# A change to a kernel

A Trainium2 kernel in raw Bass. Each change is traced through the code before it is run; then its result is given, and at the end why.

## The inputs

From the reference program:

~~~python
D_MODEL = 1024
BATCH = 1
SEQ = 256
DEPTH = 1
C_CONV = D_MODEL
K_CONV = 31
HEAD_DIM = 64
N_HEADS = D_MODEL // HEAD_DIM
N_KV_HEADS = N_HEADS // 8
GROUP = N_HEADS // N_KV_HEADS
WINDOW = 128
Q_BLOCK = 128
N_EXPERTS = 32
TOP_K = 4
D_FF = D_MODEL
SWIGLU_LIMIT = 7.0
SWIGLU_ALPHA = 1.702
MOE_BLOCK = 128
EPS = 1e-5
N_GLU = 2 * C_CONV
N_Q = N_HEADS * HEAD_DIM
N_KV = N_KV_HEADS * HEAD_DIM
N_GATE = 2 * D_MODEL
N_IN = N_GLU + N_Q + 2 * N_KV + N_GATE
kernel_name = "hybrid_conformer_swa_sink_alibi_moe"
_drawn_inputs = setup_inputs
def setup_inputs(seed: int = 0) -> dict:
    key = jax.random.key(seed)
    ks = jax.random.split(key, 26)
    f = jnp.float32
    nrm = lambda k, shape, s: jax.random.normal(k, shape, f) * s
    D, F, E = D_MODEL, D_FF, N_EXPERTS
    return {
        "x": nrm(ks[0], (BATCH, SEQ, D), 1.0),
        "g_mix": 1.0 + nrm(ks[1], (D,), 0.05),
        "w_in": nrm(ks[2], (D, N_IN), D ** -0.5),
        "b_in": nrm(ks[3], (N_IN,), 0.02),
        "conv_w": nrm(ks[4], (K_CONV, C_CONV), K_CONV ** -0.5),
        "conv_b": nrm(ks[5], (C_CONV,), 0.02),
        "conv_ln_g": 1.0 + nrm(ks[6], (C_CONV,), 0.05),
        "conv_ln_b": nrm(ks[7], (C_CONV,), 0.02),
        "w_conv_out": nrm(ks[8], (C_CONV, D), C_CONV ** -0.5),
        "b_conv_out": nrm(ks[9], (D,), 0.02),
        "attn_sinks": nrm(ks[10], (N_HEADS,), 0.5),
        "w_attn_out": nrm(ks[11], (N_Q, D), N_Q ** -0.5),
        "b_attn_out": nrm(ks[12], (D,), 0.02),
        "w_out": nrm(ks[13], (D, D), D ** -0.5),
        "g_ffn": 1.0 + nrm(ks[14], (D,), 0.05),
        "w_router": nrm(ks[15], (D, E), D ** -0.5),
        "b_router": nrm(ks[16], (E,), 0.01),
        "w_gate": nrm(ks[17], (E, D, F), D ** -0.5),
        "b_gate": nrm(ks[18], (E, F), 0.02),
        "w_up": nrm(ks[19], (E, D, F), D ** -0.5),
        "b_up": nrm(ks[20], (E, F), 0.02),
        "w_down": nrm(ks[21], (E, F, D), F ** -0.5),
        "b_down": nrm(ks[22], (E, D), 0.02),
        "g_final": 1.0 + nrm(ks[23], (D,), 0.05),
    }
def setup_inputs(seed=0):
    import zlib
    import numpy as np
    out = dict(_drawn_inputs(seed))
    spreads = {}
    factors = {'conv_ln_b': 3.074, 'b_gate': 6.501, 'b_up': 8.0, 'b_down': 6.139}
    for name, (base, spread) in spreads.items():
        noise = np.random.default_rng([zlib.crc32(name.encode()), seed]).standard_normal(out[name].shape)
        drawn = base * np.exp(spread * noise) if base else spread * noise
        out[name] = __import__('jax').numpy.asarray(drawn.astype(out[name].dtype))
    for name, factor in factors.items():
        out[name] = (out[name] * factor).astype(out[name].dtype)
    return out
~~~

## The kernel

This version passes the check below. Parts that the changes do not touch are left out, as marked.

~~~python
import concourse.bass as bass
from concourse import mybir
from contextlib import ExitStack
P = 128
D = 1024
T = 256
TT = T // P
C = D // P
KTAPS = 31
HD = 64
NH = 16
NE = 32
TOPK = 4
CAP = 64
EPS = 1e-5
PARTS = 3
LIMIT = 7.0
# ... lines 18 to 26 left out
NBLK = NE + EXTRA
# ... lines 28 to 34 left out
IN_COLS = GLU_COLS + [N_GLU + COLS * i for i in range((N_Q + N_KV + 2 * D) // COLS)]
NZ = len(IN_COLS)
N_GLUP = len(GLU_COLS)
N_QP = N_Q // COLS
KV_PIECE = N_GLUP + N_QP
GATE0 = KV_PIECE + 1
NO = D // COLS
NW = D // (P * KPP)
CONV0 = NZ
# ... lines 44 to 46 left out
EROWS = 4
EPIECE = EROWS * D
EW = D // (P * EROWS)
MROWS = EW * EROWS
MATRIX = EW * EPIECE
MPE = 3 * EW
# ... lines 53 to 57 left out
LEAD = MPE - 2 * EW
# ... lines 59 to 90 left out
def build(nc, t_in, out):
# ... lines 92 to 96 left out
    with ctx:
        def sb(name, shape, dt=f32):
            return ctx.enter_context(nc.sbuf_tensor(name, shape, dt))
        def sem(name):
            return ctx.enter_context(nc.semaphore(name))
# ... lines 102 to 123 left out
        hT = part(HT0, C, T)
# ... lines 125 to 142 left out
        cwrows = rows_d[0:KTAPS, :]
# ... lines 144 to 146 left out
        ones_h = sb("ones_bf16", [P, P], bf16)
        scales = sb("x_scales", [P, TT, P])
        before = scales[:, 0, 0:P // 2].bitcast(bf16)
# ... lines 150 to 153 left out
        xT, actT = sb("x_columns", [P, 4, 2, CAP])[:], sb("act_columns", [P, 4, 2, CAP])[:]
        yb, xg = sb("y_block", [P, 512])[:], sb("x_block", [P, 512])[:]
        gmin, hidden = sb("gate_clipped", [P, 512])[:], sb("hidden", [P, 512])[:]
        sel, selw = sb("select", [P, TT, CAP])[:], sb("select_weighted", [P, TT, 2 * CAP])[:]
# ... lines 158 to 175 left out
        ehot = sb("expert_onehot", [PARTS * NE, NBLK + 1])
        epart = sb("expert_of_partition", [PARTS * NE, 1])
        bsel = sb("bias_selector", [PARTS * NE, CAP], bf16)
# ... lines 179 to 181 left out
        def over(t, off, *dims):
            flat = t[:]
            if len(t.shape) == 3:
                flat = flat.rearrange("p a b -> p (a b)")
            if len(t.shape) == 4:
                flat = flat.rearrange("p a b c -> p (a b c)")
# ... lines 188 to 190 left out
            ap = flat[:, off:off + n]
# ... lines 192 to 196 left out
        wrt = over(gmin, 0, C, NE)
        ident4, brt, vecs = over(yb, T, NE), over(yb, T + NE, NE), over(yb, T + 2 * NE, VROWS)
        cen = cv
# ... lines 200 to 203 left out
        logit_parts = over(actT, 0, TT, P)
        logits, marked, le = over(hidden, 0, TT, LW), over(hidden, 80, TT, LW), over(hidden, 160, TT, NE)
        first_half = xg.rearrange("p (c s) -> p c s", c=C)
        cnt = over(gmin, 256, NE)
        flag = sb("flags", [P, PASSES - 1, NE])
        wT = yb[PARTS * NE:P, 0:T]
        sig = xg
        uclip = hidden
        bdown = rows_d[PARTS * NE:P, :]
        bgate, bup = bias_h[:, 0:D], bias_h[:, D:2 * D]
        bias_rest = over(xh, 0, 2 * D)[0:PARTS * NE, :]
# ... lines 215 to 220 left out
        pos, blockno, eids, zero96, enum = (part(FURTHER0 + 96, 96), part(FURTHER0 + 192, EXTRA),
                                            part(FURTHER0 + 208, EXTRA), part(FURTHER0 + 224, 96),
                                            part(FURTHER0 + 320, NE))
# ... lines 224 to 229 stand in the diff
        LOGIT_PARTS = [bank[4][:, T + t * P:T + (t + 1) * P] for t in range(TT)]
        RANKS = [bank[3][:, 0:NE], bank[4][:, NE:2 * NE]]
        COUNTS = bank[4][:, 2 * NE:3 * NE]
        FIRST_COLUMNS = [[bank[6][:, c * CAP:(c + 1) * CAP] for c in range(C)],
                         [bank[(5, 7)[c // 4]][:, c % 4 * CAP:(c % 4 + 1) * CAP] for c in range(C)]]
# ... lines 235 to 239 left out
        bgu_loaded, bdown_loaded, gfin_loaded, out_stored = sem("bgu_loaded"), sem("bdown_loaded"), sem("gfin_loaded"), sem("out_stored")
# ... lines 241 to 245 left out
        piece_done = sem("piece_done")
        squares_new, ss_sum, stds_new, rstd_new = sem("squares_new"), sem("ss_sum"), sem("stds_new"), sem("rstd_new")
        consts, gmix_loaded, cw_loaded, s_upper = sem("consts"), sem("gmix_loaded"), sem("cw_loaded"), sem("s_upper")
        bq_ready = sem("bq_ready")
        parts_done, parts_out, ident4_ready = sem("parts_done"), sem("parts_out"), sem("ident4_ready")
        bias_cut, bias_left = sem("bias_cut"), sem("bias_left")
# ... lines 252 to 264 left out
        s_masked, p_ready = sem("s_masked"), sem("p_ready")
        ln_cen, ln_z, silu_ready, sums_ready = sem("ln_cen"), sem("ln_z"), sem("silu_ready"), sem("sums_ready")
# ... lines 267 to 272 stand in the diff
                                                                sem("weights_ready"), sem("wT_out"))
        le_exp, rstd_ready, cnt_out = sem("le_exp"), sem("rstd_ready"), sem("cnt_out")
        n_ready, ov_ready, ov_step = sem("n_ready"), sem("ov_ready"), sem("ov_step")
        sel_ready, gathered, xg_out, xT_done, xT_ready = sem("sel_ready"), sem("gathered"), sem("xg_out"), sem("xT_done"), sem("xT_ready")
        selw_ready, swT_done, swT_out = sem("selw_ready"), sem("swT_done"), sem("swT_out")
        gmin_ready, sig_ready, act_steps, act_ready = sem("gmin_ready"), sem("sig_ready"), sem("act_steps"), sem("act_ready")
        actT_done, actT_out, yb_out = sem("actT_done"), sem("actT_out"), sem("yb_out")
# ... lines 280 to 286 left out
        def in_rows(flat):
            return flat.rearrange("q (p k) -> q p k", k=MROWS)
        def by_eights(flat):
            return flat.rearrange("q (k p) -> q p k", k=MROWS)
        def arrived(eng, n, later=0):
            eng.wait_ge(slot_full[n % SLOTS], 16 * (n // SLOTS + 1) + 16 * later)
        def matrix_rows(n):
            pair = n % PAIRS if n < NM else FURTHER_PAIRS[n - NM]
            return pairs[pair].rearrange("p (k n) -> p k n", k=MROWS)
        block = ctx.enter_context(nc.Block())
        @block.sync
        def _(sp):
            for t in range(TT):
                sp.dma_start(x[:, t, :], t_in["x"][0, t * P:(t + 1) * P, :]).then_inc(x_loaded[t], 16)
            sp.dma_start(vrows[0:C, :], t_in["g_mix"].rearrange("(c p) -> c p", p=P)).then_inc(gmix_loaded, 16)
            def fetch(n, dst, src):
                if n >= SLOTS:
                    sp.wait_ge(piece_done, n - SLOTS + 1)
                sp.dma_start(dst, src).then_inc(slot_full[n % SLOTS], 16)
            w_in = t_in["w_in"].rearrange("(c p) n -> p c n", p=P)
            for n, col in enumerate(IN_COLS):
                fetch(n, by_cols(n), w_in[:, :, col:col + COLS])
            for first, name in ((CONV0, "w_conv_out"), (ATTN0, "w_attn_out")):
                w = t_in[name].rearrange("(c p) n -> p c n", p=P)
                for i in range(NO):
                    fetch(first + i, by_cols(first + i), w[:, :, COLS * i:COLS * (i + 1)])
            w = t_in["w_out"].rearrange("(i k p) n -> i p k n", p=P, k=KPP)
            for i in range(NW):
                fetch(WOUT0 + i, by_rows(WOUT0 + i), w[i])
            def load(n, lo, hi, full, e, j):
                rows = t_in[("w_gate", "w_up", "w_down")[j]].rearrange("e (p k) n -> e p k n", k=MROWS)
                if isinstance(e, int):
                    src = rows[e, :, lo:hi, :].rearrange("p k n -> p (k n)")
                else:
                    src = rows[bass.ds(e, 1), :, lo:hi, :].rearrange("a p k n -> p (a k n)")
# ... lines 322 to 325 left out
            def refill(n, lo, hi):
# ... lines 327 to 329 left out
                else:
                    sp.wait_ge(piece_done, FRONT + EW * was + (hi + EROWS - 1) // EROWS)
                load(n, lo, hi, rows_full[n % PAIRS, lo], *matrix_source(n))
            sp.wait_ge(piece_done, NZ)
            first_rows(0, 0, silu_ready, 2)
            first_rows(0, 4, s_masked, 4)
            first_rows(4, 4, piece_done, CONV0 + 2)
            first_rows(1, 0, piece_done, CONV0 + 4)
            first_rows(5, 4, piece_done, CONV0 + 4)
# ... lines 339 to 355 left out
            with sp.Fori(LOOP0, (WHOLES[-1] + 1) // PAIRS) as cycle:
                for i in range(PAIRS):
                    b, j = divmod(i + 1, 3)
                    sp.wait_ge(piece_done, cycle * (PAIRS * EW) + (FRONT + EW * (i - PAIRS) + EW))
# ... lines 360 to 363 left out
            sp.wait_ge(piece_done, FRONT + EW * (NM - 3))
            sp.dma_start(gfin, t_in["g_final"].partition_broadcast(P)).then_inc(gfin_loaded, 16)
            sp.wait_ge(n_ready, 1)
            n_blocks = sp.value_load(nblk_i[0:1, 0:1], min_val=NE, max_val=NBLK)
            with sp.If(NE < n_blocks):
                sp.wait_ge(ov_ready, 1)
                sp.wait_ge(piece_done, FRONT + NE * MPE)
                with sp.Fori(NE, NBLK) as b:
                    with sp.If(b < n_blocks):
                        e = sp.value_load(eid_i[0:1, bass.ds(b - NE, 1)], min_val=0, max_val=NE - 1)
                        for j in range(3):
                            for half in range(EW):
                                sp.wait_ge(piece_done, b * MPE + (FRONT + EW * j + half - MPE + 1))
# ... lines 377 to 387 left out
        def _(pool):
# ... lines 389 to 400 left out
            step(pool.memset(ones_h[:], 1.0))
# ... lines 402 to 410 left out
            step(pool.iota(iota[:], pattern=[[0, 2], [1, CAP]], base=1, channel_multiplier=0,
# ... lines 412 to 417 left out
            step(pool.memset(ehot[:], 0.0))
            for rows in (slice(0, NE), slice(NE, 2 * NE), slice(2 * NE, 3 * NE)):
                step(pool.affine_select(out=ehot[rows, 0:NE], in_=ehot[rows, 0:NE], compare_op=ALU.not_equal, fill=1.0,
                                        base=0, pattern=[[-1, NE]], channel_multiplier=1))
            pool.dma_start(sinks, t_in["attn_sinks"].partition_broadcast(P)).then_inc(small_loaded, 16)
            pool.dma_start(brt[:], t_in["b_router"].partition_broadcast(P)).then_inc(small_loaded, 16)
            pool.dma_start(geights[:], t_in["g_ffn"].rearrange("(p k) -> p k", k=MROWS)).then_inc(geights_loaded, 16)
            pool.wait_ge(u_zero, 1)
            for i in range(N_GLUP // 2):
                pool.wait_ge(z_out, 2 * i + 2)
                pool.tensor_tensor(u[:, 2 * i:2 * i + 2, KTAPS - 1:], u[:, 2 * i:2 * i + 2, KTAPS - 1:],
                                   sigb[:, i % 2], ALU.mult).then_inc(u_ready, 1)
            pool.wait_ge(cwT, 1)
            for i, name in enumerate(("b_gate", "b_up")):
                for k in range(PARTS):
                    pool.dma_start(bias_rest[k * NE:(k + 1) * NE, i * D:(i + 1) * D], t_in[name]).then_inc(bgu_loaded, 16)
            pool.dma_start(bdown, t_in["b_down"]).then_inc(bdown_loaded, 16)
        @block.scalar
        def _(act):
            act.preload_act_table(ACT.Sqrt)
            act.wait_ge(consts, 3)
            for t in range(TT):
                act.wait_ge(x_loaded[t], 16)
                act.activation(xh[:, t, :], x[:, t, :], ACT.Square, accum_out=ss[:, 0, t:t + 1]).then_inc(squares, 1)
                act.wait_ge(squares, t + 1)
                act.activation(std[:, 0, t:t + 1], ss[:, 0, t:t + 1], ACT.Sqrt, scale=1.0 / D, bias=eps[:, 0:1]).then_inc(stds, 1)
# ... lines 444 to 453 stand in the diff
                act.wait_ge(piece_done, n + 1)
                for j in range(2):
                    last = act.activation(dst[j], bank[n % 3][:, j * T:(j + 1) * T], func,
                                          bias=vec("b_in", IN_COLS[n] // P + j))
                return last.then_inc(z_out, 1)
            for i in range(N_GLUP // 2):
# ... lines 460 to 462 left out
                act.wait_ge(piece_done, 2 * i + 2)
                for j in range(2):
                    last = act.activation(sigb[:, i % 2, j, :], bank[(2 * i + 1) % 3][:, j * T:(j + 1) * T], ACT.Sigmoid,
                                          bias=vec("b_in", IN_COLS[2 * i + 1] // P + j))
                last.then_inc(z_out, 1)
            act.wait_ge(bq_ready, 1)
            for i in range(N_QP):
                act.wait_ge(piece_done, N_GLUP + i + 1)
                for j in range(2):
                    c = 2 * i + j
                    last = act.activation(qT[:, c, :], bank[(N_GLUP + i) % 3][:, j * T:(j + 1) * T], ACT.Identity,
                                          scale=qscale[:, c:c + 1], bias=bq[:, c:c + 1])
                last.then_inc(z_out, 1)
            act.wait_ge(piece_done, KV_PIECE + 1)
            for g in range(2):
                rows = slice(g * HD, (g + 1) * HD)
                act.activation(kpad[rows, g, :], bank[KV_PIECE % 3][rows, 0:T], ACT.Identity,
                               bias=vec("b_in", IN_COLS[KV_PIECE] // P, rows))
            act.activation(vT[:], bank[KV_PIECE % 3][:, T:2 * T], ACT.Identity,
                           bias=vec("b_in", IN_COLS[KV_PIECE] // P + 1)).then_inc(z_out, 1)
# ... lines 483 to 485 left out
            def gate_piece(i):
                evacuate(GATE0 + i, [gates[:, 2 * i + j, :] for j in range(2)])
# ... lines 488 to 499 left out
            def exponentials(q):
                act.wait_ge(s_masked, q + 1)
                for j in range(4):
                    for n, (lo, hi) in enumerate(((0, P), (P, 3 * P))):
                        act.activation(sc[:, q % 2, j, lo:hi], sc[:, q % 2, j, lo:hi], ACT.Exp, scale=SCALE,
                                       bias=sneg[:, q % 2, n, j:j + 1], accum_out=ssum[:, q % 2, n, j:j + 1])
# ... lines 506 to 512 left out
            act.activation(sq, cen[:], ACT.Square).then_inc(ln_sq, 1)
# ... lines 514 to 517 left out
            act.activation(ln_stds, bank[3][:, 0:T], ACT.Sqrt, scale=1.0 / D, bias=eps[:, 0:1]).then_inc(ln_std, 1)
# ... lines 519 to 522 left out
            for c in range(C):
                if c % 4 == 0:
                    act.wait_ge(ln_z, c // 4 + 1)
                act.activation(sq[:, c, :], cen[:, c, :], ACT.Sigmoid, scale=vec("conv_ln_g", c),
                               bias=vec("conv_ln_b", c)).then_inc(ln_sig, 1)
# ... lines 528 to 538 left out
            act.wait_ge(bgu_loaded, 32 * PARTS)
            act.activation(bias_h, bias_rest, ACT.Copy).then_inc(bias_cut, 1)
            for k in range(1, PARTS):
# ... lines 542 to 545 left out
                last.then_inc(bias_cut, 1)
            act.preload_act_table(ACT.Sqrt)
            act.wait_ge(bias_cut, PARTS)
# ... lines 549 to 555 left out
            def new_std(t):
                act.wait_ge(ss_sum, t + 1)
                act.activation(std[:, 1, t:t + 1], ss[:, 1, t:t + 1], ACT.Sqrt, scale=1.0 / D,
                               bias=eps[:, 0:1]).then_inc(stds_new, 1)
# ... lines 560 to 578 left out
            def copy_y(done):
                act.wait_ge(piece_done, done)
                act.activation(yb, DN[:], ACT.Copy).then_inc(yb_out, 1)
            def moe_block(b, then_gather=True, y_before=True, y_after=False):
                act.wait_ge(gmin_ready, b + 1)
                act.activation(sig, gmin, ACT.Sigmoid, scale=ALPHA).then_inc(sig_ready, 1)
                if not then_gather:
                    act.preload_act_table(ACT.Sqrt)
                if then_gather:
                    act.wait_ge(act_steps, 2 * b + 1)
                    copy_xg(b + 1)
                if y_before:
                    copy_y(b * MPE + (FRONT - LEAD + MPE) if then_gather else FRONT + EW * (NM - 2))
                act.wait_ge(actT_done, b + 1)
                act.activation(actT, A[:].rearrange("p (k h s) -> p k h s", k=4, h=2), ACT.Copy).then_inc(actT_out, 1)
                act.wait_ge(swT_done, b + 2)
                act.activation(swT, B[:, 0:T].rearrange("p (t s) -> p t s", t=TT), ACT.Copy).then_inc(swT_out, 1)
                if y_after:
                    copy_y(b * MPE + (FRONT + MPE))
# ... lines 598 to 611 left out
            def square(t, h):
# ... lines 613 to 615 left out
                act.activation((gmin, hidden)[h], Y[t][h][:], ACT.Square, accum_out=ss[:, 2 + h, t:t + 1]).then_inc(squares, 1)
            def y_std(t):
                act.wait_ge(squares_dve, t + 1)
                act.wait_ge(squares, TT + 2 * t + 2)
                act.activation(std[:, 0, t:t + 1], ss[:, 3, t:t + 1], ACT.Sqrt, scale=1.0 / D,
                               bias=ss[:, 1, t:t + 1]).then_inc(stds, 1)
# ... lines 622 to 631 left out
        def _(dv):
# ... lines 633 to 638 left out
            for t in range(TT):
                dv.wait_ge(stds, t + 1)
                step(dv.reciprocal(rstd[:, 0, t:t + 1], std[:, 0, t:t + 1]))
                dv.tensor_scalar(diag[:, t, :], ident[:], rstd[:, 0, t:t + 1], None, ALU.mult).then_inc(diag_ready, 1)
# ... lines 643 to 648 left out
            for c in range(C):
                if c % (C // 2) == 0:
                    dv.wait_ge(xTp, 2 + c // (C // 2))
                dv.scalar_tensor_tensor(hT[:, c, :], bank[3 + c // 2][:, c % 2 * T:(c % 2 + 1) * T],
                                        vecs[:, g0 + c:g0 + c + 1], rstd_row, ALU.mult, ALU.mult).then_inc(hT_ready, 1)
# ... lines 654 to 668 left out
            dv.tensor_tensor(bq, vecs[:, q0:q0 + NH // 2], qscale, ALU.mult).then_inc(bq_ready, 1)
            dv.wait_ge(cw_out, 1)
            dv.wait_ge(vecs_out, 2)
            with dv.Fori(0, C // 2) as i:
                dv.wait_ge(u_ready, i + 1)
                for k in range(KTAPS):
                    for j in range(2):
                        src = u[:, bass.ds(2 * i + j, 1), k:k + T].rearrange("p a t -> p (a t)")
                        dst = cv[:, bass.ds(2 * i + j, 1), :].rearrange("p a t -> p (a t)")
# ... lines 678 to 711 left out
            def out_piece(k, i):
                n = (CONV0, ATTN0)[k] + i
                dv.wait_ge(piece_done, n + 1)
# ... lines 715 to 764 left out
            dv.tensor_scalar(ln_means, bank[3][:, 0:T], 1.0 / D, None, ALU.mult).then_inc(mean_out, 1)
            dv.wait_ge(mean_out, 1)
            dv.tensor_tensor(cen[:], cv[:], ln_means.unsqueeze(1).to_broadcast([P, C, T]), ALU.subtract).then_inc(ln_cen, 1)
# ... lines 768 to 774 left out
            halves = (slice(0, C // 2), slice(C // 2, C))
            for half in halves:
                dv.tensor_tensor(cen[:, half, :], cen[:, half, :], ln_rstds.unsqueeze(1).to_broadcast([P, C // 2, T]),
                                 ALU.mult).then_inc(ln_z, 1)
            dv.wait_ge(ln_z, 2)
            for c in range(C):
                dv.wait_ge(ln_sig, c + 1)
                last = dv.tensor_scalar(cen[:, c, :], cen[:, c, :], vec("conv_ln_g", c), vec("conv_ln_b", c), ALU.mult, ALU.add)
            step(last)
            for half in halves:
                dv.tensor_tensor(cen[:, half, :], cen[:, half, :], sq[:, half, :], ALU.mult).then_inc(silu_ready, 1)
# ... lines 786 to 793 left out
            def bias_less(k):
                dv.wait_ge(bias_cut, k)
                for p in range(k, PARTS):
# ... lines 797 to 799 left out
            for i in range(NO):
# ... lines 801 to 804 left out
                if 1 <= i < PARTS:
                    bias_less(i)
            g1 = VEC["g_ffn"][0]
            def add_residual(t, k):
                lo, hi = NEW_PARTS[t][k]
                if (t, k) == (TT - 1, len(NEW_PARTS[1]) - 1):
                    dv.wait_ge(piece_done, FRONT)
# ... lines 812 to 814 left out
            def gained_columns(t, k):
# ... lines 816 to 818 left out
                dv.tensor_tensor(hfT[t][:, lo // P:lo // P + n, :],
                                 bank[ROUTER_BANKS[t][k]][:, 0:hi - lo].rearrange("p (c s) -> p c s", c=n),
                                 vecs[:, g1 + lo // P:g1 + lo // P + n].unsqueeze(2).to_broadcast([P, n, P]),
                                 ALU.mult).then_inc(hfT_ready, 1)
# ... lines 823 to 834 left out
            def choose(t):
# ... lines 836 to 838 left out
                step(dv.scalar_tensor_tensor(L, LOGITS[t], rstd[:, 1, t:t + 1], brt[:], ALU.mult, ALU.add))
# ... lines 840 to 842 left out
                dv.tensor_tensor(member_h[:, t, :], marked[:, t, 0:NE], L, ALU.not_equal).then_inc(member_ready, 1)
            def ranked(t):
# ... lines 845 to 853 stand in the diff
            for k in range(2):
                gained_columns(0, k)
# ... lines 856 to 869 left out
            def select(b):
                if not isinstance(b, int) or b > 1:
                    dv.wait_ge(gathered, b - 1)
# ... lines 873 to 880 stand in the diff
                ge = geights[:].rearrange("p (h k) -> p k h", h=2).unsqueeze(3).to_broadcast([P, 4, 2, CAP])
                dv.tensor_tensor(xT, G[:].rearrange("p (k h s) -> p k h s", k=4, h=2), ge, ALU.mult).then_inc(xT_ready, 1)
            def first_tokensT():
                dv.wait_ge(geights_loaded, 16)
# ... lines 885 to 891 stand in the diff
                    if c % 4 == 0:
# ... lines 893 to 899 stand in the diff
                for t in range(TT):
                    last = dv.tensor_scalar(selw[:, t, :], iota[:].rearrange("p a s -> p (a s)"), rank[:, t, bass.ds(b, 1)],
# ... lines 902 to 912 stand in the diff
                    tokensT(b + 1)
            first_tokensT()
            for t in range(TT):
                dv.tensor_scalar(scales[:, t, :], ident[:], std[:, 1, t:t + 1], None, ALU.mult).then_inc(scales_ready, 1)
            dv.tensor_tensor(le, logits[:, :, 0:NE], m8[:, :, 0:1].to_broadcast([P, TT, NE]), ALU.subtract).then_inc(le_ready, 1)
            dv.wait_ge(le_exp, 1)
            step(dv.tensor_tensor(le, le, member_h[:], ALU.mult))
            step(dv.reduce_sum(quota[:, 1, :], le, axis=X))
            step(dv.reciprocal(quota[:, 2, :], quota[:, 1, :]))
            dv.tensor_tensor(wts[:, :, 0:NE], le, quota[:, 2, :].unsqueeze(2).to_broadcast([P, TT, NE]),
                             ALU.mult).then_inc(weights_ready, 1)
            dv.wait_ge(cnt_out, 1)
            for k in range(1, PASSES):
                last = dv.tensor_scalar(flag[:, k - 1, :], cnt, float(CAP * k), None, ALU.is_gt)
            step(last)
            step(dv.reduce_sum(nblk_f[:, 0:1], flag.rearrange("p a b -> p (a b)"), axis=X))
# ... lines 929 to 935 stand in the diff
            n_blocks = dv.value_load(nblk_i[0:1, 0:1], min_val=NE, max_val=NBLK)
            with dv.If(NE < n_blocks):
# ... lines 938 to 940 left out
                with dv.Fori(NE, NBLK) as b:
                    with dv.If(b < n_blocks):
                        moe_block(b, lead=0)
            def mean_of_half(t):
                dv.wait_ge(squares, TT + 2 * t + 1)
                dv.tensor_scalar(ss[:, 1, t:t + 1], ss[:, 2, t:t + 1], 1.0 / D, EPS, ALU.mult, ALU.add).then_inc(squares_dve, 1)
# ... lines 947 to 949 left out
            def gained(t, h):
                cols = slice(h * 512, (h + 1) * 512)
                dv.tensor_tensor(ysum[:, t, cols], Y[t][h][:], gfin[:, cols], ALU.mult).then_inc(gain_on, 1)
            def half_out(t, h):
                dv.wait_ge(rstd_ready, t + 1)
                cols = slice(h * 512, (h + 1) * 512)
                dv.scalar_tensor_tensor(ysum[:, t, cols], Y[t][h][:], rstd[:, 0, t:t + 1], gfin[:, cols],
                                        ALU.mult, ALU.mult).then_inc(ysum_ready, 1)
# ... lines 958 to 968 left out
        def _(pe):
            pe.wait_ge(consts, 2)
            def x_columns(t, chunks):
                pe.wait_ge(x_loaded[t], 16)
                for c in chunks:
# ... lines 974 to 987 left out
            def project(n, src, halves=(0, 1), ready=None, ready_by=4, chunks=range(C)):
                arrived(pe, n)
                if n >= 3:
                    m = n - 3
                    if m < NZ:
                        pe.wait_ge(z_out, m + 1)
                    else:
                        pe.wait_ge(y_out, m - NZ + 1)
                w = by_cols(n)
                for j in halves:
                    for c in chunks:
                        if ready is not None and j == 0 and c % ready_by == 0:
                            pe.wait_ge(ready, c // ready_by + 1)
                        last = pe.matmul(bank[n % 3][:, j * T:(j + 1) * T], w[:, c, j * P:(j + 1) * P], src[:, c, :],
                                         start=(c == 0), stop=(c == C - 1))
                if halves[-1] == 1 and chunks[-1] == C - 1:
                    last.then_inc(piece_done, 1)
            def scores(q):
# ... lines 1006 to 1013 left out
                for r, n, j in ((0, 1, 0), (1, 0, 0), (1, 0, 1), (0, 1, 1), (1, 1, 0), (0, 0, 0), (1, 1, 1), (0, 0, 1)):
# ... lines 1015 to 1017 left out
                    dst = bank[4 + r][:, j * T:(j + 1) * T] if n == 1 else bank[3][:, (2 * j + r) * P:(2 * j + r + 1) * P]
                    last = pe.matmul(dst, qT[rows, 2 * q + j, n * P:(n + 1) * P], kpad[rows, q // 2, 0:(n + 1) * P],
# ... lines 1020 to 1034 left out
            def attend(q):
                pe.wait_ge(pt_out, 3 * q + 3)
                kv = slice(q // 2 * HD, (q // 2 + 1) * HD)
                for dst, keys, k, start, stop in ((6, 0, 0, True, True), (7, 0, 1, True, False), (7, 1, 2, False, True)):
                    for par in range(2):
                        probs = pt[:, k, :].rearrange("p (c two s) -> p c two s", c=2, two=2)[:, :, par, :]
                        last = pe.matmul(bank[dst][par * HD:(par + 1) * HD, 0:T], v[:, keys, kv], probs,
# ... lines 1042 to 1047 left out
            project(0, hT, ready=hT_ready, ready_by=1)
# ... lines 1049 to 1051 left out
            project(1, hT)
            pe.wait_ge(cw_loaded, 16)
            for c in range(C):
                last = pe.transpose(bank[7][:, c * KTAPS:(c + 1) * KTAPS], cwrows[:, c * P:(c + 1) * P],
                                    ident[0:KTAPS, 0:KTAPS])
            last.then_inc(cwT, 1)
            for n in range(2, GATE0 + 1):
                project(n, hT)
            pe.wait_ge(z_out, GATE0)
            pe.wait_ge(vecs_out, 2)
            for t in range(TT):
                last = pe.transpose(bank[6][:, t * P:(t + 1) * P], vT[:, t * P:(t + 1) * P], ident[:])
            last.then_inc(vtr, 1)
            scores(0)
# ... lines 1066 to 1073 stand in the diff
            turn_probs(0, (0, 1))
            project(GATE0 + 6, hT, (0,), chunks=FIRST)
            turn_probs(0, (2,))
            project(GATE0 + 6, hT, (0,), chunks=REST)
            sum_over_partitions(1, 2, ln_var)
            attend(0)
            project(GATE0 + 6, hT, (1,))
# ... lines 1081 to 1083 left out
            project(GATE0 + 7, hT)
            attend(1)
            project(CONV0, cen, ready=silu_ready)
            scores(3)
            project(CONV0 + 1, cen)
            turn_probs(2, (0, 1))
            project(CONV0 + 2, cen, (0,), chunks=FIRST)
            turn_probs(2, (2,))
# ... lines 1092 to 1103 stand in the diff
            def residual(t, i, part):
                arrived(pe, WOUT0 + i)
                pe.wait_ge(mixed_ready, i + 1)
# ... lines 1107 to 1133 left out
            def add_x(t, h):
                pe.wait_ge(scales_ready, t + 1)
                pe.matmul(Y[t][h][:], scales[:, t, :], by_eights(xh[:, t, :])[:, h * CAP:(h + 1) * CAP, :], start=False, stop=False)
            def ranks(t):
                pe.wait_ge(member_ready, t + 1)
                if t == 1:
                    pe.matmul(COUNTS, ones_h[:], member_h[:, 0, :], start=True, stop=False)
# ... lines 1141 to 1146 stand in the diff
                for c in columns:
                    last = pe.matmul(FIRST_COLUMNS[t][c], xh[:, t, c * P:(c + 1) * P], sel[:, t, :], start=True, stop=True)
                    if c == C - 1 or (t == 1 and c == 3):
# ... lines 1150 to 1155 left out
            for i in range(NW - 1):
# ... lines 1157 to 1160 left out
                last.then_inc(piece_done, 1)
# ... lines 1162 to 1169 left out
            new_columns(1, 0)
            residual(1, NW - 1, 2).then_inc(piece_done, 1)
            new_columns(1, 1)
# ... lines 1173 to 1181 stand in the diff
            def gather(k):
                pe.wait_ge(sel_ready, k + TT)
                for t in range(TT):
                    for h in range(2):
                        last = pe.matmul(G[h * CAP:(h + 1) * CAP, :], sel[:, t, :], xh[:, t, h * 512:(h + 1) * 512],
# ... lines 1187 to 1193 left out
            def scatter(ends=False):
                for t in range(TT):
                    for h in range(2):
                        rows = slice(h * CAP, (h + 1) * CAP)
                        last = pe.matmul(Y[t][h][:], swT[rows, t, :], yb[rows, :], start=False, stop=ends)
                        if ends:
                            last.then_inc(y_done, 1)
            def row_arrived(n, row, cycle):
                if n >= NM:
                    if row % EROWS == 0:
                        pe.wait_ge(further_full[EW * (n - NM) + row // EROWS], cycle * 16 + (16 - 16 * NE))
# ... lines 1205 to 1215 stand in the diff
                    for k in range(EROWS):
                        row = EROWS * i + k
                        row_arrived(n, row, cycle)
                        if ready is not None:
# ... lines 1220 to 1249 stand in the diff
                    last = pe.transpose(A[:, k * P:(k + 1) * P], hidden.rearrange("q (p k) -> q k p", k=EROWS)[:, k, :],
                                        ident[:])
                last.then_inc(actT_done, 1)
            def turn_weights(b):
                pe.wait_ge(selw_ready, b + 1)
                for t in range(TT):
                    last = pe.transpose(B[:, t * P:(t + 1) * P], selw[:, t, :], ident[:])
                last.then_inc(swT_done, 1)
            def round_of(b, n, cycle=None, x_half=None):
                pe.wait_ge(actT_out, b)
                gate_product(b, n, cycle)
# ... lines 1261 to 1268 stand in the diff
                if x_half is not None:
                    add_x(*x_half)
                pe.wait_ge(yb_out, b)
# ... lines 1272 to 1283 left out
                down_product(b, NM + 2, b)
            def turn_wts():
                pe.wait_ge(weights_ready, 1)
# ... lines 1287 to 1293 stand in the diff
            gather(1)
            turn_act(0)
            tokensT(1)
            turn_weights(0)
            for b in range(1, ROUNDS * LOOP0 + 1):
                round_of(b, 3 * b - 1, x_half=divmod(b - 3, 2) if b >= 3 else None)
            with pe.Fori(LOOP0, (NE - 2) // ROUNDS) as cycle:
                for r in range(ROUNDS):
                    round_of(cycle * ROUNDS + (r + 1), 3 * (LOOP0 * ROUNDS + r + 1) - 1, cycle)
# ... lines 1303 to 1324 left out
_ORDER = ["x", "g_mix", "w_in", "b_in", "conv_w", "conv_b", "conv_ln_g", "conv_ln_b", "w_conv_out", "b_conv_out",
# ... lines 1326 to 1341 left out
~~~

## The check

Each version is built for the chip and then run in the instruction-level simulator with its race detector on. The run must end, and the outputs must be finite and agree with the reference within bounds. A version can fail by a data race, a semaphore race, a deadlock, NaN or inf, wrong values, a read of memory that it has not written, or a refusal by the build. The simulator fills memory that was never written with NaN and refuses most reads of bytes that still belong to an earlier tile.

## Change 1, to the kernel above

~~~diff
--- before.py
+++ after.py
@@ -224,6 +224,7 @@
         bank = [ctx.enter_context(nc.psum_tensor(f"bank{i}", [P, 512], f32)) for i in range(8)]
         Y = [[bank[2 * t + h] for h in range(2)] for t in range(TT)]
         A, B, G, DN = bank[4], bank[5], bank[6], bank[7]
+        FIRST_A, FIRST_B = bank[0], bank[1]
         ROW_BANKS = (7, 2)
         RESIDUAL_BANKS = ((3, 4), (5, 6, 7))
         ROUTER_BANKS = ((2, 3), (5, 6, 7))
@@ -267,6 +268,7 @@
         residual_done = sem("residual_done")
         mean_out = sem("mean_out")
         scales_ready = sem("scales_ready")
+        first_bias = sem("first_bias")
         first_columns, first_out = sem("first_columns"), sem("first_out")
         y_out, mixed_ready, xnew_ready = sem("y_out"), sem("mixed_ready"), sem("xnew_ready")
         hfT_ready, le_ready, member_ready, weights_ready, wT_out = (sem("hfT_ready"), sem("le_ready"), sem("member_ready"),
@@ -444,10 +446,10 @@
             for t in range(TT):
                 act.wait_ge(row_done, t + 1)
                 act.activation(rstd_row[:, t * P:(t + 1) * P], bank[ROW_BANKS[t]][:, 0:P], ACT.Copy).then_inc(row_out, 1)
+            act.dma_start(cwrows, t_in["conv_w"]).then_inc(cw_loaded, 16)
             for name, (row, rows) in VEC.items():
                 if name != "g_mix":
                     act.dma_start(vrows[row:row + rows, :], t_in[name].rearrange("(c p) -> c p", p=P)).then_inc(vecs_loaded, 16)
-            act.dma_start(cwrows, t_in["conv_w"]).then_inc(cw_loaded, 16)
             act.wait_ge(vecs_out, 2)
             act.dma_start(wrt, t_in["w_router"].rearrange("(c p) e -> p c e", p=P)).then_inc(wrt_loaded, 16)
             def evacuate(n, dst, func=ACT.Identity):
@@ -845,9 +847,12 @@
                 dv.wait_ge(rank_done, t + 1)
                 step(dv.scalar_tensor_tensor(rank[:, t, 0:NE], RANKS[t], 1.0, member_h[:, t, :], ALU.add, ALU.mult))
                 dv.tensor_scalar(sel[:, t, :], iota[:, 0, :], rank[:, t, 0:1], None, ALU.is_equal).then_inc(sel_ready, 1)
+            def bias_select(b):
+                return dv.tensor_scalar(bsel[:], ones_h[0:PARTS * NE, 0:CAP], ehot[:, bass.ds(b, 1)], None, ALU.mult)
             dv.wait_ge(bias_cut, PARTS)
             step(dv.memset(logits[:, :, NE:], NONE))
             dv.wait_ge(consts, 20)
+            bias_select(0).then_inc(first_bias, 1)
             for k in range(2):
                 add_residual(0, k)
             new_rstd(0)
@@ -873,8 +878,6 @@
                 for t in range(TT):
                     last = dv.tensor_scalar(sel[:, t, :], iota[:, 0, :], rank[:, t, bass.ds(b, 1)], None, ALU.is_equal)
                 last.then_inc(sel_ready, 1)
-            def bias_select(b):
-                dv.tensor_scalar(bsel[:], ones_h[0:PARTS * NE, 0:CAP], ehot[:, bass.ds(b, 1)], None, ALU.mult)
             def tokensT(b):
                 dv.wait_ge(xT_done, b)
                 bias_select(b)
@@ -885,7 +888,6 @@
                 dv.wait_ge(first_columns, 1)
                 dv.tensor_tensor(first_half, bank[6][:].rearrange("p (c s) -> p c s", c=C),
                                  geights[:].unsqueeze(2).to_broadcast([P, C, CAP]), ALU.mult).then_inc(first_out, 1)
-                bias_select(0)
                 dv.tensor_copy(cnt, COUNTS).then_inc(cnt_out, 1)
                 dv.wait_ge(first_out, 1)
                 for c in range(C):
@@ -893,7 +895,7 @@
                         dv.wait_ge(first_columns, 2 + c // 4)
                     dv.scalar_tensor_tensor(xT[:, c % 4, c // 4, :], FIRST_COLUMNS[1][c], geights[:, c:c + 1],
                                             first_half[:, c, :], ALU.mult, ALU.add).then_inc(xT_ready, 1)
-            def moe_block(b, then_gather=True, lead=LEAD):
+            def moe_block(b, then_gather=True, lead=LEAD, gate=A, up=B):
                 if then_gather:
                     select(b + 1)
                 dv.wait_ge(swT_done, b + 1)
@@ -902,11 +904,11 @@
                                             wts[:, t, bass.ds(b, 1)], ALU.is_equal, ALU.mult)
                 last.then_inc(selw_ready, 1)
                 dv.wait_ge(piece_done, b * MPE + (FRONT - lead + EW))
-                dv.tensor_scalar(gmin, A[:], LIMIT, None, ALU.min).then_inc(gmin_ready, 1)
+                dv.tensor_scalar(gmin, gate[:], LIMIT, None, ALU.min).then_inc(gmin_ready, 1)
                 dv.wait_ge(sig_ready, b + 1)
                 dv.tensor_tensor(gmin, gmin, sig, ALU.mult).then_inc(act_steps, 1)
                 dv.wait_ge(piece_done, b * MPE + (FRONT - lead + 2 * EW) if then_gather else FRONT + EW * (NM - 1))
-                dv.tensor_scalar(uclip, B[:], LIMIT, -LIMIT, ALU.min, ALU.max).then_inc(act_steps, 1)
+                dv.tensor_scalar(uclip, up[:], LIMIT, -LIMIT, ALU.min, ALU.max).then_inc(act_steps, 1)
                 dv.wait_ge(act_steps, 2 * b + 2)
                 dv.scalar_tensor_tensor(hidden, uclip, 1.0, gmin, ALU.add, ALU.mult).then_inc(act_ready, 1)
                 if then_gather:
@@ -929,7 +931,7 @@
             dv.tensor_scalar(nblk_i[:], nblk_f[:, 0:1], float(NE), None, ALU.add).then_inc(n_ready, 1)
             dv.wait_ge(swT_done, 1)
             dv.tensor_copy(wT, DN[PARTS * NE:P, 0:T]).then_inc(wT_out, 1)
-            moe_block(0, lead=0)
+            moe_block(0, lead=0, gate=FIRST_A, up=FIRST_B)
             with dv.Fori(1, NE - 1) as b:
                 moe_block(b)
             moe_block(NE - 1, then_gather=False)
@@ -1066,8 +1068,9 @@
             for i in range(1, 5):
                 project(GATE0 + i, hT)
             sum_over_partitions(0, 1, ln_mean)
+            project(GATE0 + 5, hT, (0,))
             scores(1)
-            project(GATE0 + 5, hT)
+            project(GATE0 + 5, hT, (1,))
             FIRST, REST = range(C // 2), range(C // 2, C)
             pe.wait_ge(cw_out, 1)
             pe.wait_ge(v_out, 1)
@@ -1092,12 +1095,13 @@
             project(CONV0 + 2, cen, (0,), chunks=REST)
             attend(2)
             project(CONV0 + 2, cen, (1,))
+            project(CONV0 + 3, cen, (0,), chunks=FIRST)
             turn_probs(3, (0, 1))
-            project(CONV0 + 3, cen, (0,), chunks=FIRST)
+            project(CONV0 + 3, cen, (0,), chunks=REST)
             turn_probs(3, (2,))
-            project(CONV0 + 3, cen, (0,), chunks=REST)
+            project(CONV0 + 3, cen, (1,), chunks=FIRST)
             attend(3)
-            project(CONV0 + 3, cen, (1,))
+            project(CONV0 + 3, cen, (1,), chunks=REST)
             pe.wait_ge(ot_out, 4)
             for i in range(NO):
                 project(ATTN0 + i, oT)
@@ -1141,6 +1145,12 @@
                     pe.matmul(COUNTS, ones_h[:], member_h[:, 1, :], start=False, stop=True)
                     pe.matmul(RANKS[1], ones_h[:], member_h[:, 0, :], start=True, stop=False)
                 pe.matmul(RANKS[t], before, member_h[:, t, :], start=(t == 0), stop=True).then_inc(rank_done, 1)
+            def in_half(flat, h):
+                return flat[:, h * 512:(h + 1) * 512]
+            def by_half(flat, h):
+                return flat.rearrange("q (p h k) -> q h p k", h=2, k=EROWS)[:, h]
+            def first_biases(dst, bias, h):
+                pe.matmul(dst[h * CAP:(h + 1) * CAP, :], bsel[:], by_half(bias, h), start=True, stop=False)
             def first_gather(t, columns=range(C)):
                 pe.wait_ge(xh_ready, t + 1)
                 pe.wait_ge(sel_ready, t + 1)
@@ -1173,9 +1183,15 @@
             router_logits(1, 0)
             new_columns(1, 2)
             router_logits(1, 1)
+            pe.wait_ge(bias_cut, PARTS)
+            pe.wait_ge(first_bias, 1)
+            first_biases(FIRST_A, bgate, 0)
             router_logits(1, 2)
+            first_biases(FIRST_A, bgate, 1)
+            first_biases(FIRST_B, bup, 0)
             sum_of_parts(1)
             first_gather(0, range(5))
+            first_biases(FIRST_B, bup, 1)
             ranks(1)
             first_gather(0, range(5, C))
             first_gather(1)
@@ -1205,11 +1221,7 @@
                 elif row in dict(parts_of(n)):
                     pe.wait_ge(rows_full[n % PAIRS, row],
                                landed(n, row) if cycle is None else cycle * 16 + (landed(n, row) - 16 * LOOP0))
-            def in_half(flat, h):
-                return flat[:, h * 512:(h + 1) * 512]
-            def by_half(flat, h):
-                return flat.rearrange("q (p h k) -> q h p k", h=2, k=EROWS)[:, h]
-            def product(dst, n, lhs, bias=None, cycle=None, halves=(0, 1), ready=None):
+            def product(dst, n, lhs, bias=None, cycle=None, halves=(0, 1), ready=None, begun=False, between=None):
                 rows = matrix_rows(n)
                 cols = by_half if bias is not None else in_half
                 for i in halves:
@@ -1220,30 +1232,35 @@
                             pe.wait_ge(ready, row + 1)
                         for h in range(2):
                             last = pe.matmul(dst[h * CAP:(h + 1) * CAP, :], lhs(row), cols(rows[:, row, :], h),
-                                             start=(row == 0), stop=(row == MROWS - 1))
+                                             start=(row == 0 and not begun), stop=(row == MROWS - 1))
                         if row in ROWS_USED.get(n, ()):
                             last.then_inc(rows_done, 1)
-                    last.then_inc(piece_done, 1)
-                    if i == 0 and bias is not None:
+                        if k == EROWS - 1:
+                            last.then_inc(piece_done, 1)
+                        if between is not None:
+                            between(row)
+                    if i == 0 and bias is not None and not begun:
                         for h in range(2):
                             pe.matmul(dst[h * CAP:(h + 1) * CAP, :], bsel[:], by_half(bias, h),
                                       start=False, stop=False)
-            def start_y():
-                pe.wait_ge(wT_out, 1)
-                pe.wait_ge(bdown_loaded, 16)
-                for t in range(TT):
-                    for h in range(2):
-                        pe.matmul(Y[t][h][:], wT[:, t * P:(t + 1) * P], bdown[:, h * 512:(h + 1) * 512],
-                                  start=True, stop=False)
+            def start_y(row):
+                if row == 1:
+                    pe.wait_ge(wT_out, 1)
+                    pe.wait_ge(bdown_loaded, 16)
+                if row % 2 == 1:
+                    t, h = divmod(row // 2, 2)
+                    pe.matmul(Y[t][h][:], wT[:, t * P:(t + 1) * P], bdown[:, h * 512:(h + 1) * 512],
+                              start=True, stop=False)
             def gate_product(b, n, cycle=None):
                 if n > 0:
                     pe.wait_ge(xT_ready, b + C)
-                product(A, n, lambda c: xT[:, c % 4, c // 4, :], bgate, cycle, ready=xT_ready if n == 0 else None)
+                product(A if n > 0 else FIRST_A, n, lambda c: xT[:, c % 4, c // 4, :], bgate, cycle,
+                        ready=xT_ready if n == 0 else None, begun=(n == 0))
             def up_product(n, cycle=None):
-                product(B, n, lambda c: xT[:, c % 4, c // 4, :], bup, cycle)
+                product(B if n > 1 else FIRST_B, n, lambda c: xT[:, c % 4, c // 4, :], bup, cycle, begun=(n == 1))
             def down_product(b, n, cycle=None):
                 pe.wait_ge(actT_out, b + 1)
-                product(DN, n, lambda c: actT[:, c % 4, c // 4, :], None, cycle)
+                product(DN, n, lambda c: actT[:, c % 4, c // 4, :], None, cycle, between=start_y if n == 4 else None)
             def turn_act(b):
                 pe.wait_ge(act_ready, b + 1)
                 for k in range(EROWS):
@@ -1261,8 +1278,6 @@
                 pe.wait_ge(swT_out, b)
                 up_product(n + 1, cycle)
                 gather(b + 1)
-                if n + 2 == 4:
-                    start_y()
                 down_product(b - 1, n + 2, cycle)
                 turn_act(b)
                 tokensT(b + 1)
@@ -1287,7 +1302,6 @@
                 for t in range(TT):
                     last = pe.matmul(DN[PARTS * NE:P, t * P:(t + 1) * P], wts[:, t, 0:NE], ident[:], start=True, stop=True)
                 last.then_inc(swT_done, 1)
-            pe.wait_ge(bias_cut, PARTS)
             gate_product(0, 0)
             turn_wts()
             up_product(1)
~~~

### Trace

1. The diff, hunk by hunk.
- Names `FIRST_A, FIRST_B` for PSUM banks 0 and 1; adds semaphore `first_bias`.
- ACT: the `cwrows` load moves ahead of the `vrows` loads.
- DVE: `bias_select` is defined earlier, and `bias_select(0)` runs after `consts` reaches 20, incrementing `first_bias`; it leaves `first_tokensT`.
- DVE: `moe_block` takes `gate`/`up`; block 0 reads banks 0 and 1.
- PE: half of `project(GATE0 + 5)` moves ahead of `scores(1)`; the `CONV0 + 3` parts move around `turn_probs(3, ...)` and `attend(3)`.
- PE: `first_biases` writes banks 0 and 1 between router products.
- PE: `product` gains `begun` and `between`; `piece_done` moves inside the row loop.
- PE: `start_y()` becomes `start_y(row)`, run between the rows of down product n=4; the old call and the old `bias_cut` wait go.

2. `cwrows` load. Does another reader depend on the old order? PE waits `cw_loaded` 16, its own semaphore, and `vecs_loaded` still counts only the vector loads. Nothing printed joins the two counts.

3. Early bias. DVE writes `bsel` from `ones_h` and `ehot` after `consts` 20, then increments `first_bias`. PE waits `bias_cut` PARTS and `first_bias` 1 before the first `first_biases`. The next write of `bsel` is in `tokensT(1)`, behind `xT_done` 1, which PE raises only after the four early matmuls. The operands are bf16 `bsel` and bf16 `bias_h`, as in the older bias matmuls. This access is ordered.

4. Accumulation bits. `first_biases(FIRST_A, bgate, 0)` starts on partitions 0-63 of bank 0, and h=1 starts on 64-127; the same holds for bank 1. The Trainium skill (PSUM page) says a first matmul clears bits for the whole bank over the quadrants it writes. The two halves are in different quadrants, so neither clears the other. Each covers 512 columns, and `begun` gives `start=False` at row 0, so gate and up add to the bias. The later bias is skipped by `not begun`. Every bias is added once.

5. Banks 0 and 1 before that. The last projections rotate over banks 0-2. Router work printed uses banks 2, 3, 5, 6, 7, and residuals 3-7. PE's `residual` waits `mixed_ready`, whose producer follows the evacuations of the attention pieces in the dataflow; the exact lines are left out. No printed line shows another owner of banks 0 and 1 in this stretch.

6. Split projections. `project(GATE0 + 5, hT, (0,))` waits z_out GATE0+3, a wait which formerly followed `scores(1)`. `scores(0)` is already issued, so ACT is not shown waiting for scores(1) first; ACT's order is left out. `piece_done` rises only when the last half and last chunk are done, so it rises once per piece. For `CONV0 + 3`, half 0 FIRST and REST, then half 1 FIRST and REST, run in this order: starts at c=0, stops at c=7, one increment. The DVE order around `y_out` is left out, so no cycle can be shown.

7. Counts in `product`. EW = 1024/(128*4) = 2, EROWS = 4, MPE = 6, LEAD = 6 - 4 = 2. Row 3 and row 7 each increment `piece_done`, twice per matrix as before. If a row is in ROWS_USED, its last matmul increments `rows_done`. Running totals over FRONT: gate 0 gives 2, up 0 gives 4, gate 1 gives 6, up 1 gives 8, down 0 gives 10. DVE's wait for block 1's gate is 6 + FRONT - 2 + 2 = FRONT+6, which agrees.

8. `start_y(row)` trips. Row 1 waits `wT_out` 1 and `bdown_loaded` 16, then divmod(0, 2) = (0, 0). Row 3 gives (0, 1), row 5 gives (1, 0), row 7 gives (1, 1). All four Y banks start once. Are banks 0 and 1 free? PE waited `act_ready` 1 in `turn_act(0)`, and DVE raises it after reading both FIRST banks. That closes it.

9. Does row 0 of down 0 overwrite DN[96:128] before `wT` is copied, since the wait now follows row 1? `down_product` waits `actT_out` 1, which follows `actT_done`, which follows `act_ready` 1. DVE copies `wT` before `moe_block(0)` in its queue, and the Trainium skill (PSUM page) calls VectorE's queue strict FIFO; furthermore `hidden` depends on later block-0 steps, long after that copy. The DN overwrite is held.

10. Who overwrites `wT` itself? `wT = yb[PARTS * NE:P, 0:T]`, that is yb partitions 96-127, columns 0-255. The start_y matmuls read it as `wT[:, t * P:(t + 1) * P]`. ACT writes all of `yb` in `copy_y`: `act.wait_ge(piece_done, done)` then `act.activation(yb, DN[:], ACT.Copy)`. For block 1, `done` = 6 + FRONT - 2 + 6 = FRONT+10.

11. Which PE instruction produces FRONT+10? By step 7 it is row 7, h=1 of down product n=4: `if k == EROWS - 1: last.then_inc(piece_done, 1)`. The next statement is `between(row)`, so `start_y(7)` is issued afterwards. It reads wT columns 128-255 for Y[1][1], and its own completion increments nothing that ACT waits on before `copy_y`. In the old code `start_y()` stood wholly before `down_product`, so the same count covered all its reads.

12. Could another ACT wait cover that last read? Ahead of `copy_y` in block 1, ACT waits `gmin_ready` 2, `act_steps` 3 and whatever `copy_xg(2)` needs, namely the gather issued before down 0. The later `actT_done` 2 wait comes after `copy_y`. None of them follows the row-7 start matmul. Both accesses touch yb partitions 96-127, columns 128-255: PE reads, ACT writes, unordered. Rows 1, 3 and 5 precede the incrementing matmul and are covered by PE's in-order completion.

13. Weighing. The early biases, the borrowed banks and the counts hold on the printed lines. The unordered pair of step 12 occurs on every run, because the increment always precedes the reader in PE's queue. Values could still come out right if the matmul reads first, but a race detector judges ordering. The forecast is a data race on `yb`/`wT` between ACT's first y copy and PE's last Y start.

Verdict before the run: it fails with a data race (chance of passing: 5 in 100).

### Result

The version failed with a data race.

~~~text
RaceCondition: Single-core race (core 0)
WRITE(y_block) without proper synchronization with prior op READ(y_block) which is PE instruction #807, but this WRITE is only synchronized with PE instructions through #806.
Prior Instruction I-3522 :  PE Matmult out=[dt.float32@bank3_set:[[512, 128], [1, 512]]] in=[dt.float32@conv_w_rows_then_biases_set+98816:[[1024, 32], [1, 512]], dt.float32@y_block_set+49280:[[512, 32], [1, 128]]] start_tensor_calc=True stop_tensor_calc=False tile_size=(32, 128) tile_position=(96, 0) 
Current Instruction I-729 : ACT Activation wait:S[piece_done]>=R[Activation_tmp_726] out=[dt.float32@y_block_set:[[512, 128], [1, 512]]] in=[dt.float32@bank7_set:[[512, 128], [1, 512]], 0, 1, 0] func=ActivationFunctionType.Copy  update:S[yb_out]++1
~~~

## Trying a fix

Steps 10 to 12 found this: PE #807 is the row-7 start, reading `y_block` partitions 96-127; ACT's `copy_y` is ordered only through #806, the incrementing matmul. A repair must issue all four starts before row 7's increment; even rows do so and keep the interleaving.

~~~diff
--- before.py
+++ after.py
@@ -1245,8 +1245,8 @@
                                       start=False, stop=False)
             def start_y(row):
-                if row == 1:
+                if row == 0:
                     pe.wait_ge(wT_out, 1)
                     pe.wait_ge(bdown_loaded, 16)
-                if row % 2 == 1:
+                if row % 2 == 0:
                     t, h = divmod(row // 2, 2)
                     pe.matmul(Y[t][h][:], wT[:, t * P:(t + 1) * P], bdown[:, h * 512:(h + 1) * 512],
~~~

Rows 0, 2, 4 and 6 still map to the four Y banks once each, and the last start now precedes row 7's matmuls, so FRONT+10 covers every read of `wT`. No count changes. Banks 0 and 1 are already free after `act_ready` 1, and the waits still precede the first start. The remaining risk is a later fault in the left-out lines that the early stop hid, which seems small. Chance of passing: 90 in 100.

The patched version passed the check.

The pass confirms the order: the starts after rows 0, 2, 4 and 6 precede row 7's increment. It covers the simulator; the patched version was not run on a chip. The patch cures the fault and keeps the interleaving, but each start, and with the first start the two waits, comes one row earlier. The sentence "A repair must issue all four starts before row 7's increment" is too strict: the starts could keep their places if ACT's copy also waited for a count that the last start raises; that was not run either. The forecast's risk from left-out lines did not appear.

## Why change 1 failed

A count covers the matmuls up to the one that raises it, by the in-order completion on the Trainium skill's TensorE page; a read issued later is outside it. Before the change, `start_y()` stood wholly before `down_product`, so the same count covered every read of `wT`.

A chip has no ordering here either, but whether ACT's write would overtake the matmul's read is not settled and not run.

The trace in hindsight. The forecast of the trace was right. Steps 10 to 12 decided it, and the message confirms the engines, the buffer and the one-instruction gap.

Step 5 is false where it says "Router work printed uses banks 2, 3, 5, 6, 7": `LOGIT_PARTS`, `RANKS[1]` and `COUNTS` lie in `bank[4]`. Banks 0 and 1 are still not among them.

Steps 5 and 6 rested partly on left-out lines, as did the `copy_xg(2)` part of step 12. The pass of the patched version settles the early biases, borrowed banks and moved projections for the simulator, though no run tested those hunks alone. The message prints no block number, but a wait that covers PE only through #806 is the wait for FRONT+10, which by step 10 is the first y copy's.

To carry over. When matmuls are interleaved into a product that increments a semaphore, check that every added read of a buffer comes no later than the increment that lets another engine overwrite it, or is covered by another wait of that engine, including through an alias such as `wT` in `yb`.
